# A change to a kernel

A Trainium2 kernel in raw Bass. Each change is traced through the code before it is run; then its result is given, and at the end why.

## The inputs

From the reference program:

~~~python
D_MODEL = 1024
BATCH = 1
SEQ = 512
DEPTH = 1
EPS = 1e-6
MLA_HEADS = 8
MLA_Q_LORA = 256
MLA_KV_LORA = 256
MLA_NOPE = 64
MLA_ROPE = 32
MLA_V = 64
MLA_QK = MLA_NOPE + MLA_ROPE
MLA_W = MLA_HEADS * MLA_V
ROPE_THETA = 10000.0
Q_BLOCK = 128
DN_HEADS = 8
DN_DK = 64
DN_DV = 64
DN_KW = DN_HEADS * DN_DK
DN_VW = DN_HEADS * DN_DV
DN_CONV = 5
DN_CHUNK = 64
MEM_TOKENS = 256
MEM_HEADS = 4
MEM_HD = 128
MEM_W = MEM_HEADS * MEM_HD
N_BRANCH = 3
D_FF = -(-8 * D_MODEL // (3 * 256)) * 256
IN_SIZES = (MLA_Q_LORA, MLA_KV_LORA, MLA_ROPE,
            DN_KW, DN_KW, DN_VW, DN_VW,
            2 * DN_HEADS, 2 * DN_HEADS,
            MEM_W,
            N_BRANCH * D_MODEL)
IN_COLS = sum(IN_SIZES)
kernel_name = "hybrid_mla_gdn_mem_encoder"
_drawn_inputs = setup_inputs
def setup_inputs(seed: int = 0) -> dict:
    key = jax.random.key(seed)
    ks = iter(jax.random.split(key, 40))
    f32 = jnp.float32
    nrm = lambda shape, fan_in: jax.random.normal(next(ks), shape, f32) * (fan_in ** -0.5)
    gain = lambda shape: 1.0 + 0.02 * jax.random.normal(next(ks), shape, f32)
    L = DEPTH
    x = jax.random.normal(next(ks), (BATCH, SEQ, D_MODEL), f32)
    mem = jax.random.normal(next(ks), (BATCH, MEM_TOKENS, D_MODEL), f32)
    positions = (jnp.arange(SEQ, dtype=jnp.int32)[None, :]
                 + jax.random.randint(next(ks), (BATCH, 1), 0, 4096, dtype=jnp.int32))
    a_log = jnp.log(jax.random.uniform(next(ks), (L, 2, DN_HEADS), f32, 1.0, 16.0))
    dt = jnp.exp(jax.random.uniform(next(ks), (L, 2, DN_HEADS), f32,
                                    float(np.log(1e-3)), float(np.log(1e-1))))
    dt_bias = dt + jnp.log(-jnp.expm1(-dt))
    return {
        "x": x,
        "mem": mem,
        "positions": positions,
        "norm_mix": gain((L, D_MODEL)),
        "w_in": nrm((L, D_MODEL, IN_COLS), D_MODEL),
        "mla_q_norm": gain((L, MLA_Q_LORA)),
        "mla_w_uq": nrm((L, MLA_Q_LORA, MLA_HEADS * MLA_QK), MLA_Q_LORA),
        "mla_kv_norm": gain((L, MLA_KV_LORA)),
        "mla_w_ukv": nrm((L, MLA_KV_LORA, MLA_HEADS * (MLA_NOPE + MLA_V)), MLA_KV_LORA),
        "dn_conv": nrm((L, DN_CONV, 2 * DN_KW + DN_VW), DN_CONV),
        "dn_a_log": a_log,
        "dn_dt_bias": dt_bias,
        "dn_out_norm": gain((L, DN_DV)),
        "mem_norm": gain((L, D_MODEL)),
        "mem_w_kv": nrm((L, D_MODEL, 2 * MEM_W), D_MODEL),
        "w_branch_mla": nrm((L, MLA_W, D_MODEL), MLA_W),
        "w_branch_dn": nrm((L, DN_VW, D_MODEL), DN_VW),
        "w_branch_mem": nrm((L, MEM_W, D_MODEL), MEM_W),
        "w_out": nrm((L, D_MODEL, D_MODEL), D_MODEL),
        "norm_ffn": gain((L, D_MODEL)),
        "ffn_w_gate_up": nrm((L, D_MODEL, 2 * D_FF), D_MODEL),
        "ffn_w_down": nrm((L, D_FF, D_MODEL), D_FF),
        "final_norm": gain((D_MODEL,)),
    }
def setup_inputs(seed=0):
    import zlib
    import numpy as np
    out = dict(_drawn_inputs(seed))
    spreads = {}
    factors = {'norm_mix': 4.131,
     'mla_q_norm': 21.451,
     'mla_kv_norm': 23.465,
     'dn_out_norm': 24.93,
     'mem_norm': 29.369,
     'norm_ffn': 13.97,
     'final_norm': 22.575}
    for name, (base, spread) in spreads.items():
        noise = np.random.default_rng([zlib.crc32(name.encode()), seed]).standard_normal(out[name].shape)
        drawn = base * np.exp(spread * noise) if base else spread * noise
        out[name] = __import__('jax').numpy.asarray(drawn.astype(out[name].dtype))
    for name, factor in factors.items():
        out[name] = (out[name] * factor).astype(out[name].dtype)
    return out
~~~

## The kernel

This version passes the check below. Parts that the changes do not touch are left out, as marked.

~~~python
from contextlib import ExitStack
import concourse.bass as bass
from concourse import mybir
import numpy as np
F32 = mybir.dt.float32
F32R = mybir.dt.float32r
BF16 = mybir.dt.bfloat16
I32 = mybir.dt.int32
ALU = mybir.AluOpType
ACT = mybir.ActivationFunctionType
AX = mybir.AxisListType
P = 128
SEQ, D = 512, 1024
NT, KD = SEQ // P, D // P
MEM = 256
NM = MEM // P
EPS = 1e-6
H, NOPE, ROPE, DV = 8, 64, 32, 64
QK = NOPE + ROPE
LORA = 256
MH, MHD = 4, 128
DK = 64
# ... lines 23 to 27 left out
CHUNKS = SEQ // 64
BLOCK = 16
# ... lines 30 to 37 stand in the diff
PI_C = float(np.float32(TWO_PI - PI_A - PI_B))
# ... lines 39 to 61 left out
def weight_blocks(w_in, w_uq, w_ukv, w_mem, w_br, w_out, w_gu, w_dn):
    def rows(w, c0, n, k0=0, k=KD):
        return w[k0 * P:(k0 + k) * P, c0:c0 + n].rearrange("(k p) n -> p k n", p=P)
# ... lines 65 to 93 left out
def psum_uses():
# ... lines 95 to 98 left out
    def turn(key, banks):
        n = ring.get(banks, 0)
        ring[banks] = n + 1
        use(key, banks[n % len(banks)])
    low, high, every = (0, 1, 2, 3), (4, 5, 6, 7), tuple(range(8))
# ... lines 104 to 124 left out
    def attention(name, heads, score_banks):
        for n in range(NT * heads):
            turn((name, "S", n), score_banks)
        for n in range(NT * heads):
            turn((name, "PT", n), (4, 5))
        for t in range(NT):
            turn((name, "O", t), (6, 7))
# ... lines 132 to 151 stand in the diff
        turn(("Df", kind, g, p), banks)
        turn(("Db", kind, g, p), banks)
    def both(kind, g, banks=high):
# ... lines 155 to 159 left out
    for n in range(NT * H):
        if n % H == 2 and n > H:
# ... lines 162 to 174 stand in the diff
            elif i == 2:
# ... lines 176 to 186 stand in the diff
            for p in range(2):
                turn(("P1", g, s, p), turning)
# ... lines 189 to 235 left out
def hybrid_encoder_kernel(nc, tables, x, mem, positions, norm_mix, w_in, mla_q_norm, mla_w_uq, mla_kv_norm,
# ... lines 237 to 247 left out
    RAW = 3
    ctx = ExitStack()
    with ctx:
# ... lines 251 to 260 left out
        KB = 1024
        ident = put("ident", [P, P])
# ... lines 263 to 266 left out
        block_t = put("block_t", [P, 128])
# ... lines 268 to 286 left out
        rstd = put("rstd", [P, 64])
# ... lines 288 to 305 left out
        def v(name, shape, kb, dt=F32):
# ... lines 307 to 313 stand in the diff
        table_in = v("table_in", [P, MASKS, P], 80)
# ... lines 315 to 319 left out
        v_mla = v("v_mla", [P, NT, 512], 64)
# ... lines 321 to 325 left out
        mv_tok = v("mv_tok", [P, NM, 512], 100)
# ... lines 327 to 329 left out
        qT = v("qT", [QK, H, SEQ], 72)
# ... lines 331 to 343 stand in the diff
        state_g = v("state_g", [P, 2, 4, P], 20)
# ... lines 345 to 349 left out
        in_ring = lambda name, shape, kb, dt=F32: at(name, shape, dt, ring + kb * KB)
# ... lines 351 to 355 left out
        Zcomp = in_ring("Zcomp", [P, NT, H, BLOCK], 20)
        dec_up = in_ring("dec_up", [P, 2, 4, P], 24)
        dec_lo = in_ring("dec_lo", [P, 2, 4, P], 28)
# ... lines 359 to 364 stand in the diff
        oT_hi = v("oT_hi", [P, 3, 4, SEQ], 56, F32R)
        oT_lo = v("oT_lo", [P, 3, 4, SEQ], 80, F32R)
        sig = v("sig", [P, 6, SEQ], 32)
        part = v("part", [P, 2, SEQ], 44)
# ... lines 369 to 380 left out
        def sem(name):
            return ctx.enter_context(nc.semaphore(name))
# ... lines 383 to 407 left out
        q_roped = sem("q_roped")
        qT_ready = sem("qT_ready")
        k_copied = sem("k_copied")
        k_placed = sem("k_placed")
        kT_ready = sem("kT_ready")
# ... lines 413 to 417 left out
        rowq_ready = sem("rowq_ready")
# ... lines 419 to 425 stand in the diff
        block_masked = sem("block_masked")
        inverse_ready = sem("inverse_ready")
# ... lines 428 to 435 left out
        kb_ready = sem("kb_ready")
# ... lines 437 to 457 left out
        def bank(key, parts=P, cols=512):
            return psum[0:parts, uses[key][0], 0:cols]
        def claim(pe, key):
            b, n = uses[key]
            if n > 0:
                pe.wait_ge(bank_free[b], n)
        def filled(eng, key):
            b, n = uses[key]
            eng.wait_ge(bank_full[b], n + 1)
        def released(eng, key):
            b, n = uses[key]
            eng.wait_ge(bank_free[b], n + 1)
        def full(key):
            return bank_full[uses[key][0]]
        def free(key):
            return bank_free[uses[key][0]]
# ... lines 474 to 492 left out
        def heads(ap, n=DK):
            return ap.unsqueeze(2).broadcast_to([P, ap.shape[1], n])
# ... lines 495 to 506 left out
        def _(sp):
# ... lines 508 to 539 left out
            for n, (name, sources, k, width) in enumerate(blocks):
# ... lines 541 to 553 left out
                dst = w_raw[n % RAW][:, 0:k * width].rearrange("p (k n) -> p k n", k=k)
# ... lines 555 to 564 left out
        def _(pool):
# ... lines 566 to 578 left out
            pool.dma_start(mem_tok[:, :, :], mem[0].rearrange("(t p) d -> p t d", p=P)).then_inc(mem_landed, 16)
            link_n = [0]
            def link(ins):
                link_n[0] += 1
                ins.then_inc(pool_done, 1)
                pool.wait_ge(pool_done, link_n[0])
            def rotate(xh, n, cb, sb, scratch, done, count):
# ... lines 586 to 588 left out
                for dst, half, table in ((t[0], lo_, cb), (t[1], hi_, sb), (t[2], lo_, sb)):
                    link_n[0] += 1
                    pool.tensor_tensor(dst, half, table, ALU.mult).then_inc(pool_done, 1)
                link(pool.tensor_tensor(t[3], hi_, cb, ALU.mult))
                link(pool.tensor_tensor(lo_, t[0], t[1], ALU.subtract))
                pool.tensor_tensor(hi_, t[2], t[3], ALU.add).then_inc(done, 1)
# ... lines 595 to 599 left out
            for t in range(NT):
                released(pool, ("uqA", t))
                released(pool, ("uqB", t))
                qh = qk_tok[:, t % 2, :].rearrange("p (h n) -> p h n", n=QK)[:, :, NOPE:QK]
# ... lines 604 to 615 stand in the diff
                    if g > 0:
                        filled(pool, ("kbt", g - 1, d))
                    pool.tensor_tensor(kb_tok[:, d, :].rearrange("p (h n) -> p h n", n=DK),
                                       k_tok[:, t, :].rearrange("p (h n) -> p h n", n=DK),
                                       heads(neg_beta[:, col(t, d):col(t, d) + 8]), ALU.mult).then_inc(kb_ready, 1)
# ... lines 621 to 626 left out
            def join(g, p):
# ... lines 628 to 630 left out
                pool.tensor_tensor(lt, lt, dec_lo[:, p, :, :], ALU.add).then_inc(lt_ready, 1)
            def split_blocks(q):
                pool.wait_ge(blocks_in[q], 16)
                if q > 0:
                    pool.wait_ge(inverse_ready, q)
# ... lines 636 to 656 left out
            def scan_inputs(g):
                for d in range(2):
# ... lines 659 to 662 left out
                    pool.tensor_tensor(rv, v_tok[:, t, :].rearrange("p (h n) -> p h n", n=DV),
                                       heads(dg[:, 3, col(t, d):col(t, d) + 8]), ALU.mult).then_inc(vb_ready, 1)
            def scan_states(g):
# ... lines 666 to 676 stand in the diff
            for g in range(NT):
# ... lines 678 to 683 left out
                if g == 2:
# ... lines 685 to 693 stand in the diff
            for p in range(2):
# ... lines 695 to 702 stand in the diff
                    if s < LEVELS - 1:
# ... lines 704 to 727 left out
        def _(pe):
# ... lines 729 to 810 left out
            def attention(name, nh, nk, q_of, k_of, v_of, width, beside=lambda n: None):
                total = NT * nh
                cols = nk * P
                def scores(n):
# ... lines 815 to 817 left out
                    pe.matmul(bank(key, P, cols), q_of(h)[:, t * P:(t + 1) * P], k_of(h), start=True,
                              stop=True).then_inc(full(key), 1)
                def turn(n):
                    key = (name, "PT", n)
                    released(pe, (name, "S", n))
                    claim(pe, key)
                    for k in range(nk):
                        m = pe.transpose(bank(key)[:, k * P:(k + 1) * P], p_tok[:, n % 2, k * P:(k + 1) * P], ident[:, :])
                    m.then_inc(full(key), 1)
                def values(n):
# ... lines 828 to 835 left out
                    m.then_inc(full(key) if h == nh - 1 else pv_done, 1)
                def rows(t):
                    key = (name, "oT", t)
                    claim(pe, key)
                    released(pe, (name, "O", t))
                    for k in range(4):
                        m = pe.transpose(bank(key)[:, k * P:(k + 1) * P], o_row[:, k * P:(k + 1) * P], ident[:, :])
# ... lines 843 to 848 stand in the diff
# ... lines 849 to 851 left out
                    if n % nh == min(2, nh - 1) and n > nh:
# ... lines 853 to 862 stand in the diff
                by_token(("uqB", t), ("uq", 0), 512, 768, cT_hi, cT_lo, t, k_n=2)
            def up_kv(t):
                by_token(("kvA", t), ("ukv", 0), 0, 512, cT_hi, cT_lo, t, k_n=2, k0=2)
                by_token(("kvB", t), ("ukv", 0), 512, 1024, cT_hi, cT_lo, t, k_n=2, k0=2)
            def head_T(which, t, ready):
                pe.wait_ge(ready, t + 1)
                for g in range(2):
                    key = (which, t, g)
                    claim(pe, key)
                    for j in range(4):
                        h = 4 * g + j
                        m = pe.transpose(bank(key, QK)[:, j * P:(j + 1) * P], qk_tok[:, t % 2, h * QK:(h + 1) * QK],
                                         ident[:, :])
                    m.then_inc(full(key), 1)
            def to_tokens(t, pt):
                key = ("tok", t, pt)
                claim(pe, key)
# ... lines 880 to 899 stand in the diff
                pe.wait_ge(rowq_ready, 1)
                key = ("rows",)
# ... lines 902 to 914 stand in the diff
                    key = ("kbt", g, d)
                    claim(pe, key)
                    pe.wait_ge(kb_ready, 2 * g + d + 1)
                    for j in range(4):
                        m = pe.transpose(bank(key)[:, j * P:(j + 1) * P], kb_tok[:, d, j * P:(j + 1) * P], ident[:, :])
                    m.then_inc(full(key), 1)
            def decay(kind, g, p):
                pe.wait_ge(rows_ready, 3)
                for d, key in ((0, ("Df", kind, g, p)), (1, ("Db", kind, g, p))):
                    claim(pe, key)
                    q = slice(32 * tile_of(g, d), 32 * tile_of(g, d) + 32)
                    pe.matmul(bank(key), lhs_rows[q, d, :], rhs_rows[q, d, p, :, :].rearrange("p j n -> p (j n)"), start=True,
                              stop=True).then_inc(full(key), 1)
            def pairs(kind, g, d):
# ... lines 929 to 933 left out
                for j in range(4):
                    for p in range(2):
                        key = (kind, g, d, p)
                        half = slice(64 * p, 64 * p + 64)
                        rhs = kbT[half, d, j, :] if kind == "G" else dnT[half, j, t * P:(t + 1) * P]
                        m = pe.matmul(bank(key)[:, j * P:(j + 1) * P], dnT[half, 4 + j, t * P:(t + 1) * P], rhs, start=True,
                                      stop=True)
# ... lines 941 to 955 stand in the diff
                    elif i == 2:
                        scaled_keys(g)
                    else:
                        if (g, i) == (0, 3):
# ... lines 960 to 966 stand in the diff
                    key = ("X1", g, p)
                    claim(pe, key)
# ... lines 969 to 971 left out
                    m.then_inc(full(key), 1)
            def level_first(g, s):
                for p in range(2):
# ... lines 975 to 983 left out
                    m.then_inc(full(key), 1)
# ... lines 985 to 1041 left out
            def scan_outputs(g):
                for d in range(2):
# ... lines 1044 to 1051 left out
                    m.then_inc(full(key), 1)
            def scan_update(g):
                for d in range(2):
# ... lines 1055 to 1061 left out
                    m.then_inc(full(key), 1)
# ... lines 1063 to 1069 left out
                by_feature(("z", k), ("z", k // 2), k % 2 * P, hT_hi, hT_lo)
# ... lines 1071 to 1076 stand in the diff
                        start_sum(g)
# ... lines 1078 to 1179 left out
        def _(act):
            link_n = [0]
            def link(ins):
                link_n[0] += 1
                ins.then_inc(act_done, 1)
                act.wait_ge(act_done, link_n[0])
            def A(o, i, f=ACT.Copy, **kw):
                return nc.scalar.activation(o, i, f, **kw)
# ... lines 1188 to 1287 left out
            for i in range(4):
                prep(after(("mkv", i)))
                for j in range(2):
                    if i < 2:
                        key, dst, sc = ("mk", 2 * i + j), mkT[:, 2 * i + j, :], MHD ** -0.5
                    else:
                        key, dst, sc = ("mv", i - 2, j), mv_tok[:, j, 256 * (i - 2):256 * (i - 2) + 256], 1.0
# ... lines 1295 to 1297 left out
            def attention(name, nh, nk, base_n, dst, beside=lambda n: None):
                cols = nk * P
                for n in range(NT * nh):
                    t, h = divmod(n, nh)
                    key = (name, "S", n)
                    act.wait_ge(max_ready, base_n + n + 1)
                    if n >= 2:
                        filled(act, (name, "PT", n - 2))
                    if h == 0 and t >= 2:
                        released(act, (name, "O", t - 2))
                    ins = A(p_tok[:, n % 2, 0:cols], bank(key, P, cols), ACT.Exp, bias=smax[:, n % 4:n % 4 + 1],
                            accum_out=ssum[:, t % 2, h:h + 1])
                    ins.then_inc(free(key), 1)
# ... lines 1311 to 1317 stand in the diff
                ins = A(dst[:, :, t * P:(t + 1) * P], bank(key).rearrange("p (k n) -> p k n", k=4))
                ins.then_inc(free(key), 1)
            act.wait_ge(gc_ready, 1)
            link(A(dg[:, 4, :], dg[:, 0, :], ACT.Exp))
# ... lines 1322 to 1327 stand in the diff
                    key = (which, t, g)
# ... lines 1329 to 1365 stand in the diff
                    filled(act, key)
# ... lines 1367 to 1371 left out
            def gap(kind, g, p):
# ... lines 1373 to 1376 left out
                A(dec[:, p, :, :], bank(key).rearrange("p (h n) -> p h n", h=4), ACT.Relu, scale=-1.0).then_inc(free(key), 1)
            def decayed(kind, g, p):
                released(act, ("Db", kind, g, p))
# ... lines 1380 to 1396 stand in the diff
                    if i < 2:
# ... lines 1398 to 1405 stand in the diff
                    key = ("X1", g, p)
# ... lines 1407 to 1420 left out
                    A(r_tok[:, d, :], bank(key)).then_inc(free(key), 1)
# ... lines 1422 to 1427 stand in the diff
                    if s < LEVELS - 1:
# ... lines 1429 to 1523 left out
        def _(dve):
            link_n = [0]
            def link(ins):
                link_n[0] += 1
                ins.then_inc(dve_done, 1)
                dve.wait_ge(dve_done, link_n[0])
# ... lines 1530 to 1635 left out
            def attention(name, nh, nk, pv_before, beside=lambda n: None):
                cols = nk * P
                width = 512 // nh
                def top(n):
                    filled(dve, (name, "S", n))
                    if n >= 4:
                        released(dve, (name, "S", n - 4))
                    dve.tensor_reduce(smax[:, n % 4:n % 4 + 1], bank((name, "S", n), P, cols), AX.X, ALU.max,
                                      negate=True).then_inc(max_ready, 1)
                def turned(n):
                    key = (name, "PT", n)
                    filled(dve, key)
                    if n >= 2:
                        if (n - 2) % nh == nh - 1:
                            filled(dve, (name, "O", (n - 2) // nh))
                        else:
                            dve.wait_ge(pv_done, pv_before + (n - 2) // nh * (nh - 1) + (n - 2) % nh + 1)
                    ins = dve.tensor_copy(pT[:, n % 2, 0:cols], bank(key, P, cols))
                    ins.then_inc(free(key), 1)
                def divide(t):
                    key = (name, "O", t)
                    filled(dve, key)
                    first = 0 if name == "mem" else NT
                    link(dve.reciprocal(rinv[:, t % 2, 0:nh], ssum[:, t % 2, 0:nh]))
                    if first + t > 0:
                        prev = (name, "oT", t - 1) if t else ("mem", "oT", NT - 1)
                        filled(dve, prev)
                    ins = tt(o_row[:, :].rearrange("p (h n) -> p h n", n=width),
                             bank(key).rearrange("p (h n) -> p h n", n=width), heads(rinv[:, t % 2, 0:nh], width), ALU.mult)
                    ins.then_inc(free(key), 1)
                top(0)
# ... lines 1667 to 1672 stand in the diff
                    beside(n)
                divide(NT - 1)
# ... lines 1675 to 1686 left out
            for t in range(NT):
                for pt in range(2):
                    n = 2 * t + pt
                    released(dve, ("tok", t, pt))
                    dve.tensor_reduce(small[:, 0, pt * 32 + t * 8:pt * 32 + t * 8 + 8],
                                      square2[:, n % 2, :].rearrange("p (h n) -> p h n", n=DK), AX.X,
                                      ALU.add).then_inc(sq_ready, 1)
            dve.wait_ge(sq_ready, 2 * NT)
            rsqrt("qk", slice(0, 64), 1.0, rstd[:, :])
            dve.tensor_scalar(rstd[:, 0:32], rstd[:, 0:32], DK ** -0.5, None, ALU.mult).then_inc(rstd_dn, 1)
# ... lines 1697 to 1710 left out
            for t in range(NT):
# ... lines 1712 to 1715 left out
                dst = qk_tok[:, t % 2, :].rearrange("p (h n) -> p h n", n=QK)
# ... lines 1717 to 1755 left out
            diag = flat.rearrange("p (i s) -> p i s", s=BLOCK + 1)
# ... lines 1757 to 1788 stand in the diff
            def block_joined(q):
                link(dve.memset(diag[:, BLOCK:2 * BLOCK, 0:1], 0.0))
                square_of = lambda a: a.rearrange("p (i k) -> p i k", i=BLOCK)
                tt(square_of(block_in[:, :]), square_of(block_fb[:, 0, 0:256]),
# ... lines 1793 to 1803 stand in the diff
                            gap("L", g, p)
                        elif i == 3:
                            upper(g, p)
                        elif i == 4:
# ... lines 1808 to 1824 stand in the diff
                for p in range(2):
# ... lines 1826 to 1893 left out
            def scan_update(g):
                for d in range(2):
# ... lines 1896 to 1899 left out
                    for p in range(2):
                        h = slice(64 * p, 64 * p + 64)
                        src, dst = quad(key)[h, :, h], state[h, d, :, h]
# ... lines 1903 to 1909 left out
            for g in range(NT):
# ... lines 1911 to 1913 left out
                for s in range(FIRST, LEVELS):
# ... lines 1915 to 1927 left out
                    if s == 5:
                        gap("A", g, 1)
                        if last > 0:
# ... lines 1931 to 1943 stand in the diff
                if last >= 0:
# ... lines 1945 to 1952 stand in the diff
# ... lines 1953 to 1955 left out
            for t in range(NT):
                dve.wait_ge(o_squared, t + 1)
                dve.tensor_reduce(small[:, 0, t * 8:t * 8 + 8], square2[:, t % 2, :].rearrange("p (h n) -> p h n", n=DV),
                                  AX.X, ALU.add).then_inc(sq_ready, 1)
            prep(("gate", 0, 0))
            dve.wait_ge(sq_ready, 3 * NT)
# ... lines 1962 to 1965 left out
            for t in range(NT):
                ov = o_tok[:, t, :].rearrange("p (h n) -> p h n", n=DV)
                tt(ov, ov, heads(rstd[:, 32 + t * 8:32 + t * 8 + 8]), ALU.mult).then_inc(o_norm, 1)
# ... lines 1969 to 2078 left out
~~~

## The check

Each version is built for the chip and then run in the instruction-level simulator with its race detector on. The run must end, and the outputs must be finite and agree with the reference within bounds. A version can fail by a data race, a semaphore race, a deadlock, NaN or inf, wrong values, a read of memory that it has not written, or a refusal by the build. The simulator fills memory that was never written with NaN and refuses most reads of bytes that still belong to an earlier tile. The race detector takes semaphore waits and drains, with what follows from them, as order. Queue order serves between TensorE's matmuls and transposes, except in the row-tile case below; on another engine it does not order a compute instruction's write after an earlier compute instruction's read, whatever the distance. It also counts as data races, when nothing orders them, two engines on one PSUM bank and 32-partition quadrant, reads included; two matmuls from different row tiles of one tiling mode into one bank and quadrant; and two Pool instructions in which different Q7 cores both read or both write the same 16 partitions, the cores being counted from each operand's start partition. A wait on an engine's compute instruction covers its earlier compute instructions. Most reads of SBUF or PSUM bytes last written under another tensor's name are refused, padding included.

## Change 1, to the kernel above

~~~diff
--- before.py
+++ after.py
@@ -30,8 +30,9 @@
 FIRST = 4
 SPAN = LEVELS - FIRST
 MASKS = 1 + 2 * SPAN
-PREP0 = 5
-INVERT0 = 21
+PREP0 = 1
+VALUES0 = PREP0 + 5 * NT
+INVERT0 = 16
 TWO_PI = 2 * np.pi
 PI_A = 6.28125
 PI_B = float(np.float32(round((TWO_PI - PI_A) * 2 ** 19) / 2 ** 19))
@@ -132,20 +133,24 @@
     attention("mem", MH, (0, 1, 2))
     for t in range(NT):
         turn(("mem", "oT", t), (3,))
-    for t in range(NT + 1):
-        if t < NT:
-            turn(("uqA", t), low)
-            turn(("uqB", t), low)
-            for part in range(2):
-                turn(("tok", t, part), high)
-        if t > 0:
-            for g in range(2):
-                turn(("qT", t - 1, g), high)
+    def heads(which, t):
+        for g in range(2):
+            turn((which, t, g), high)
+    for t in range(NT):
+        turn(("uqA", t), low)
+        turn(("uqB", t), low)
+        for part in range(2):
+            turn(("tok", t, part), high)
+        if t > 1:
+            heads("qT", t - 2)
     for t in range(NT):
         turn(("kvA", t), low)
         turn(("kvB", t), low)
-        for g in range(2):
-            turn(("kT", t, g), high)
+        heads("qT" if t < 2 else "kT", (t + 2) % NT)
+    heads("kT", 2)
+    for k in range(3):
+        turn(("kT4", k), high)
+    heads("kT", 3)
     attention("mla", H, (0, 1))
     turning = (2, 3)
     def decay(kind, g, p, banks):
@@ -162,13 +167,8 @@
             turn(("mla", "oT", n // H - 1), turning)
         if n == 0:
             turn(("rows",), turning)
-        elif n < 3:
-            for t in (2 * n - 2, 2 * n - 1):
-                turn(("tok", t, 2), turning)
-        elif n < PREP0:
-            for k in (2 * n - 6, 2 * n - 5):
-                turn(("kT4", k), turning)
-        elif n < PREP0 + 5 * NT:
+            turn(("kT4", 3), turning)
+        elif n < VALUES0:
             g, i = divmod(n - PREP0, 5)
             if i < 2:
                 decay("L", g, i, turning)
@@ -176,11 +176,15 @@
                 both("kbt", g, turning)
             else:
                 pairs("G", g, i - 3, turning)
-    turn(("mla", "oT", NT - 1), turning)
+        elif n < VALUES0 + 2:
+            for t in (2 * (n - VALUES0), 2 * (n - VALUES0) + 1):
+                turn(("tok", t, 2), turning)
     for g in range(NT):
         last = g - 1
         for p in range(2):
             turn(("X1", g, p), turning)
+        if g == 0:
+            turn(("mla", "oT", NT - 1), turning)
         for p in range(2):
             use(("Zc", g, p), p)
         for s in range(FIRST, LEVELS):
@@ -307,7 +311,7 @@
             return at(name, shape, dt, v0 + int(kb * KB))
         dnT = v("dnT", [P, CT, SEQ], 0)
         zT = v("zT", [P, 4, SEQ], 24)
-        oT_mla = v("oT_mla", [P, 4, SEQ], 32)
+        oT_mla = v("oT_mla", [P, 4, SEQ], 48)
         oT_mem = v("oT_mem", [P, 4, SEQ], 40)
         x_tok = v("x_tok", [P, NT, D], 56)
         square = v("square", [P, D], 92)
@@ -331,13 +335,10 @@
         kT = v("kT", [QK, H, SEQ], 88)
         qk_tok = v("qk_tok", [P, 2, H * QK], 24)
         rope_x = at("rope_x", [P, 4, 128], F32, v0 + 30 * KB)
-        k_raw = v("k_raw", [P, NT, 512], 32)
-        k_tok = v("k_tok", [P, NT, 512], 48)
+        k_tok = v("k_tok", [P, NT, 512], 32)
         v_tok = v("v_tok", [P, NT, 512], 56)
         o_tok = v("o_tok", [P, NT, 512], 64)
         square2 = v("square2", [P, 2, 512], 88)
-        kb_tok = v("kb_tok", [P, 2, 512], 16)
-        block_p = v("block_p", [P, 1024], 20)
         row_mid = v("row_mid", [P, 2, P], 104)
         rowq = v("rowq", [P, 2, NT, 32], 105)
         state = v("state", [P, 2, 4, P], 16)
@@ -359,6 +360,8 @@
         T1 = in_ring("T1", [P, 2, 4, P], 40)
         Zs = in_ring("Zs", [P, 2, 4, P], 44)
         rhs_rows = in_ring("rhs_rows", [P, 2, 2, 4, P], 48, F32R)
+        kb_tok = in_ring("kb_tok", [P, 2, 512], 40)
+        block_p = [in_ring("block_p0", [P, 1024], 44), v("block_p1", [P, 1024], 20)]
         block_n = nc.dram_tensor("block_n", (NT, H, P // BLOCK, BLOCK, BLOCK), F32, kind="Internal").ap()
         block_x = nc.dram_tensor("block_x", (NT, H, P // BLOCK, BLOCK, BLOCK), F32, kind="Internal").ap()
         oT_dn = v("oT_dn", [P, 4, SEQ], 0)
@@ -419,7 +422,7 @@
         nb_ready = sem("nb_ready")
         tok_ready = sem("tok_ready")
         sq_ready = sem("sq_ready")
-        k_raw_copied = sem("k_raw_copied")
+        k_copied_tok = sem("k_copied_tok")
         lt_ready = sem("lt_ready")
         blocks_out = [sem(f"blocks_out{g}") for g in range(NT)]
         blocks_in = [sem(f"blocks_in{q}") for q in range(2)]
@@ -604,12 +607,11 @@
                 cb, sb = (c[:, t, :].unsqueeze(1).broadcast_to([P, H, ROPE // 2]) for c in (cos, sin))
                 rotate(qh, H, cb, sb, rope_x, q_roped, t + 1)
             pool.wait_ge(rstd_dn, 1)
-            pool.wait_ge(k_raw_copied, NT)
+            pool.wait_ge(k_copied_tok, NT)
+            for t in range(NT):
+                kv_ = k_tok[:, t, :].rearrange("p (h n) -> p h n", n=DK)
+                pool.tensor_tensor(kv_, kv_, heads(rstd[:, 32 + t * 8:32 + t * 8 + 8]), ALU.mult).then_inc(tok_ready, 1)
             filled(pool, ("kvB", NT - 1))
-            for t in range(NT):
-                shown = lambda buf: buf[:, t, :].rearrange("p (h n) -> p h n", n=DK)
-                sc = heads(rstd[:, 32 + t * 8:32 + t * 8 + 8])
-                pool.tensor_tensor(shown(k_tok), shown(k_raw), sc, ALU.mult).then_inc(tok_ready, 1)
             def scale_keys(g):
                 for d in range(2):
                     t = tile_of(g, d)
@@ -666,11 +668,10 @@
                 for d in range(2):
                     t = tile_of(g, d)
                     if 0 < g < NT - 1:
+                        pool.wait_ge(inverse_ready, 2)
                         released(pool, ("KV", g - 1, d))
                         sv, gv = (b[:, d, :, :].rearrange("p j (u n) -> p (j u) n", u=2) for b in (state, state_g))
                         pool.tensor_tensor(gv, sv, heads(egl[:, col(t, d):col(t, d) + 8]), ALU.mult).then_inc(sg_ready, 1)
-            for t in range(NT):
-                released(pool, ("tok", t, 2))
             pool.wait_ge(tok_ready, NT)
             pool.wait_ge(nb_ready, 1)
             scale_keys(0)
@@ -685,9 +686,8 @@
                     split_blocks(0)
                 for p in range(2):
                     join(g, p)
-            for d in range(2):
-                filled(pool, ("kbt", NT - 1, d))
-            pool.wait_ge(kb_ready, 2 * NT)
+            for t in range(NT):
+                released(pool, ("tok", t, 2))
             pool.memset(state[:, :, :, :], 0.0).then_inc(state_zero, 1)
             for p in range(2):
                 first_inverse(0, p)
@@ -695,8 +695,6 @@
                 first_chosen(0, p)
             split_blocks(1)
             filled(pool, ("mla", "S", NT * H - 1))
-            for t in range(NT):
-                released(pool, ("tok", t, 2))
             scan_inputs(0)
             for g in range(NT):
                 for s in range(FIRST, LEVELS):
@@ -843,6 +841,7 @@
                     m.then_inc(full(key), 1)
                 scores(0)
                 scores(1)
+                beside(-1)
                 for n in range(total):
                     turn(n)
                     if n + 2 < total:
@@ -853,10 +852,10 @@
                         rows(n // nh - 1)
                     beside(n)
                 values(total - 1)
-                rows(NT - 1)
+                return rows
             released(pe, ("mv", 1, NM - 1))
             attention("mem", MH, NM, lambda h: mqT[:, h, :], lambda h: mkT[:, h, :],
-                      lambda k, h: mv_tok[:, k, h * MHD:(h + 1) * MHD], MHD)
+                      lambda k, h: mv_tok[:, k, h * MHD:(h + 1) * MHD], MHD)(NT - 1)
             need(("uq", 0))
             def up_q(t):
                 by_token(("uqA", t), ("uq", 0), 0, 512, cT_hi, cT_lo, t, k_n=2)
@@ -880,20 +879,31 @@
                 for j in range(4):
                     m = pe.transpose(bank(key)[:, j * P:(j + 1) * P], dnT[:, 4 * pt + j, t * P:(t + 1) * P], ident[:, :])
                 m.then_inc(full(key), 1)
+            def turn_keys(k):
+                key = ("kT4", k)
+                claim(pe, key)
+                for t in range(NT):
+                    pe.wait_ge(tok_ready, t + 1)
+                    m = pe.transpose(bank(key)[:, t * P:(t + 1) * P], k_tok[:, t, k * P:(k + 1) * P], ident[:, :])
+                m.then_inc(full(key), 1)
             pe.wait_ge(dnT_ready, CT)
-            for t in range(NT + 1):
-                if t < NT:
-                    up_q(t)
-                    for pt in range(2):
-                        to_tokens(t, pt)
-                if t > 0:
-                    head_T("qT", t - 1, q_roped)
+            for t in range(NT):
+                up_q(t)
+                for pt in range(2):
+                    to_tokens(t, pt)
+                if t > 1:
+                    head_T("qT", t - 2, q_roped)
             need(("ukv", 0))
-            for t in range(NT + 1):
-                if t < NT:
-                    up_kv(t)
-                if t > 0:
-                    head_T("kT", t - 1, k_placed)
+            for t in range(NT):
+                up_kv(t)
+                if t < 2:
+                    head_T("qT", t + 2, q_roped)
+                else:
+                    head_T("kT", t - 2, k_placed)
+            head_T("kT", 2, k_placed)
+            for k in range(3):
+                turn_keys(k)
+            head_T("kT", 3, k_placed)
             released(pe, ("qT", NT - 1, 1))
             released(pe, ("kT", NT - 1, 1))
             def turn_rows():
@@ -902,13 +912,6 @@
                 claim(pe, key)
                 for d in range(2):
                     m = pe.transpose(bank(key)[:, d * P:(d + 1) * P], rowq[:, d, :, :].rearrange("p t r -> p (t r)"), ident[:, :])
-                m.then_inc(full(key), 1)
-            def turn_keys(k):
-                key = ("kT4", k)
-                claim(pe, key)
-                for t in range(NT):
-                    pe.wait_ge(tok_ready, t + 1)
-                    m = pe.transpose(bank(key)[:, t * P:(t + 1) * P], k_tok[:, t, k * P:(k + 1) * P], ident[:, :])
                 m.then_inc(full(key), 1)
             def scaled_keys(g):
                 for d in range(2):
@@ -941,15 +944,10 @@
                         if j == 3:
                             m.then_inc(full(key), 1)
             def beside_attention(n):
-                if n == 0:
+                if n == -1:
                     turn_rows()
-                elif n < 3:
-                    for t in (2 * n - 2, 2 * n - 1):
-                        to_tokens(t, 2)
-                elif n < PREP0:
-                    for k in (2 * n - 6, 2 * n - 5):
-                        turn_keys(k)
-                elif n < PREP0 + 5 * NT:
+                    turn_keys(3)
+                elif PREP0 <= n < VALUES0:
                     g, i = divmod(n - PREP0, 5)
                     if i < 2:
                         decay("L", g, i)
@@ -960,7 +958,10 @@
                             for k in range(4):
                                 released(pe, ("kT4", k))
                         pairs("G", g, i - 3)
-            attention("mla", H, NT, lambda h: qT[:, h, :], lambda h: kT[:, h, :],
+                elif VALUES0 <= n < VALUES0 + 2:
+                    for t in (2 * (n - VALUES0), 2 * (n - VALUES0) + 1):
+                        to_tokens(t, 2)
+            turn_out = attention("mla", H, NT, lambda h: qT[:, h, :], lambda h: kT[:, h, :],
                       lambda k, h: v_mla[:, k, h * DV:(h + 1) * DV], DV, beside_attention)
             def first_inverse(g):
                 for p in range(2):
@@ -1071,6 +1072,8 @@
             for g in range(NT):
                 last = g - 1
                 first_inverse(g)
+                if g == 0:
+                    turn_out(NT - 1)
                 for s in range(FIRST, LEVELS):
                     level_first(g, s)
                     if s == 4:
@@ -1311,7 +1314,6 @@
                     if h == min(4, nh - 1) and t > 0:
                         out_T(name, t - 1, dst)
                     beside(n)
-                out_T(name, NT - 1, dst)
             def out_T(name, t, dst):
                 key = (name, "oT", t)
                 filled(act, key)
@@ -1322,6 +1324,7 @@
             link(A(edec[:, :], dg[:, 5, :], ACT.Exp))
             A(egl[:, :], dg[:, 1, :], ACT.Exp).then_inc(gc_ready, 1)
             attention("mem", MH, NM, 0, oT_mem)
+            out_T("mem", NT - 1, oT_mem)
             prep(("ukv", 0))
             def heads_T(which, dst, t, ready):
                 for g in range(2):
@@ -1329,37 +1332,46 @@
                     filled(act, key)
                     ins = A(dst[:, 4 * g:4 * g + 4, t * P:(t + 1) * P], bank(key, QK).rearrange("p (h n) -> p h n", h=4))
                     ins.then_inc(free(key), 1)
-            for t in range(NT + 1):
-                if t < NT:
-                    if t >= 2:
-                        filled(act, ("qT", t - 2, 1))
-                    for key, c0, c1 in ((("uqA", t), 0, 512), (("uqB", t), 512, 768)):
-                        filled(act, key)
-                        ins = A(qk_tok[:, t % 2, c0:c1], bank(key, P, c1 - c0), scale=QK ** -0.5)
-                        ins.then_inc(free(key), 1)
-                    for pt in range(2):
-                        key = ("tok", t, pt)
-                        filled(act, key)
-                        if pt == 1:
-                            A(k_raw[:, t, :], bank(key)).then_inc(k_raw_copied, 1)
-                        n = 2 * t + pt
-                        if n >= 2:
-                            act.wait_ge(sq_ready, n - 1)
-                        A(square2[:, n % 2, :], bank(key), ACT.Square).then_inc(free(key), 1)
-                if t > 0:
-                    heads_T("qT", qT, t - 1, qT_ready)
+            for t in range(NT):
+                if t >= 2:
+                    filled(act, ("qT", t - 2, 1))
+                for key, c0, c1 in ((("uqA", t), 0, 512), (("uqB", t), 512, 768)):
+                    filled(act, key)
+                    ins = A(qk_tok[:, t % 2, c0:c1], bank(key, P, c1 - c0), scale=QK ** -0.5)
+                    ins.then_inc(free(key), 1)
+                for pt in range(2):
+                    key = ("tok", t, pt)
+                    filled(act, key)
+                    if pt == 1:
+                        A(k_tok[:, t, :], bank(key)).then_inc(k_copied_tok, 1)
+                    n = 2 * t + pt
+                    if n >= 2:
+                        act.wait_ge(sq_ready, n - 1)
+                    A(square2[:, n % 2, :], bank(key), ACT.Square).then_inc(free(key), 1)
+                if t > 1:
+                    heads_T("qT", qT, t - 2, qT_ready)
             root("qk", small[:, 2, :], small[:, 1, :])
             act.wait_ge(sq_ready, 2 * NT)
-            for t in range(NT + 1):
-                if t < NT:
-                    for i, nm in enumerate(("kvA", "kvB")):
-                        key = (nm, t)
-                        filled(act, key)
-                        kvh = bank(key).rearrange("p (h n) -> p h n", n=128)
-                        A(v_mla[:, t, 256 * i:256 * i + 256].rearrange("p (h n) -> p h n", n=DV),
-                          kvh[:, :, NOPE:128]).then_inc(k_copied, 1)
-                if t > 0:
-                    heads_T("kT", kT, t - 1, kT_ready)
+            for t in range(NT):
+                for i, nm in enumerate(("kvA", "kvB")):
+                    key = (nm, t)
+                    filled(act, key)
+                    kvh = bank(key).rearrange("p (h n) -> p h n", n=128)
+                    A(v_mla[:, t, 256 * i:256 * i + 256].rearrange("p (h n) -> p h n", n=DV),
+                      kvh[:, :, NOPE:128]).then_inc(k_copied, 1)
+                if t < 2:
+                    heads_T("qT", qT, t + 2, qT_ready)
+                else:
+                    heads_T("kT", kT, t - 2, kT_ready)
+            heads_T("kT", kT, 2, kT_ready)
+            def turned_normed(k):
+                key = ("kT4", k)
+                filled(act, key)
+                A(dnT[:, 4 + k, :], bank(key)).then_inc(free(key), 1)
+            for k in range(3):
+                turned_normed(k)
+            heads_T("kT", kT, 3, kT_ready)
+            turned_normed(3)
             def turned_keys(g):
                 for d in range(2):
                     key = ("kbt", g, d)
@@ -1380,17 +1392,12 @@
                 A(dec[:, p, :, :], dec[:, p, :, :], ACT.Exp).then_inc(dec_ready, 1)
             def beside_attention(n):
                 m = n - 1
-                if m in (1, 2):
-                    for t in (2 * m - 2, 2 * m - 1):
+                if VALUES0 <= m < VALUES0 + 2:
+                    for t in (2 * (m - VALUES0), 2 * (m - VALUES0) + 1):
                         key = ("tok", t, 2)
                         filled(act, key)
                         A(v_tok[:, t, :], bank(key)).then_inc(free(key), 1)
-                elif 2 < m < PREP0:
-                    for k in (2 * m - 6, 2 * m - 5):
-                        key = ("kT4", k)
-                        filled(act, key)
-                        A(dnT[:, 4 + k, :], bank(key)).then_inc(free(key), 1)
-                elif PREP0 <= m < PREP0 + 5 * NT:
+                elif PREP0 <= m < VALUES0:
                     g, i = divmod(m - PREP0, 5)
                     if 0 < i < 3:
                         decayed("L", g, i - 1)
@@ -1398,8 +1405,6 @@
                         gap("L", g, i)
                     elif i == 2:
                         turned_keys(g)
-            filled(act, ("kvB", NT - 1))
-            act.wait_ge(tok_ready, NT)
             attention("mla", H, NT, NT * MH, oT_mla, beside_attention)
             def first_sum(g):
                 for p in range(2):
@@ -1422,6 +1427,8 @@
             for g in range(NT):
                 last = g - 1
                 first_sum(g)
+                if g == 0:
+                    out_T("mla", NT - 1, oT_mla)
                 for s in range(FIRST, LEVELS):
                     if s in (5, 6):
                         decayed("A", g, s - 5)
@@ -1667,6 +1674,8 @@
                 for n in range(NT * nh):
                     if n + 1 < NT * nh:
                         top(n + 1)
+                    if n == 0:
+                        beside(-1)
                     turned(n)
                     if n % nh == 1 and n > nh:
                         divide(n // nh - 1)
@@ -1757,32 +1766,43 @@
             def block_parts(b):
                 corner = flat.rearrange("p (m s) -> p m s", s=34 * b)[:, :, 0:32 * b].rearrange("p m (i w) -> p m i w", w=BLOCK)
                 return corner[:, :, 0:b, 0:b], corner[:, :, 0:b, b:2 * b], corner[:, :, b:2 * b, b:2 * b]
-            def block_terms(b, left, right):
+            def block_terms(q, b, left, right):
                 m = 16 // b
                 each = right.rearrange("p m j k -> p m k j")
                 if b == 8:
-                    terms = block_p[:, :].rearrange("p (m i k j) -> p m i k j", m=m, i=b, k=b)
+                    terms = block_p[q][:, :].rearrange("p (m i k j) -> p m i k j", m=m, i=b, k=b)
                     for n in range(m):
                         ins = tt(terms[:, n], left[:, n].unsqueeze(2).broadcast_to([P, b, b, b]),
                                  each[:, n].unsqueeze(1).broadcast_to([P, b, b, b]), ALU.mult)
                 else:
-                    terms = block_p[:, 0:m * b ** 3].rearrange("p (i m k j) -> p m i k j", m=m, i=b, k=b)
+                    terms = block_p[q][:, 0:m * b ** 3].rearrange("p (i m k j) -> p m i k j", m=m, i=b, k=b)
                     for n in range(b):
                         ins = tt(terms[:, :, n], left[:, :, n].unsqueeze(2).broadcast_to([P, m, b, b]), each, ALU.mult)
                 link(ins)
                 return terms
-            def block_right(b):
+            def block_right_terms(q, b):
                 x11, n12, x22 = block_parts(b)
-                block_terms(b, n12, x22)
-                link(dve.tensor_reduce(block_t[:, 0:16 * b], block_p[:, 0:16 * b * b].rearrange("p (a j) -> p a j", j=b), AX.X, ALU.add))
-            def block_left(b):
+                block_terms(q, b, n12, x22)
+            def block_right_sums(q, b):
+                link(dve.tensor_reduce(block_t[:, 0:16 * b], block_p[q][:, 0:16 * b * b].rearrange("p (a j) -> p a j", j=b), AX.X, ALU.add))
+            def block_left_terms(q, b):
                 x11, n12, x22 = block_parts(b)
                 order = "p (m i k) -> p m i k" if b == 8 else "p (i m k) -> p m i k"
-                terms = block_terms(b, x11, block_t[:, 0:16 * b].rearrange(order, m=16 // b, i=b))
+                block_terms(q, b, x11, block_t[:, 0:16 * b].rearrange(order, m=16 // b, i=b))
+            def block_left_sums(q, b):
+                x11, n12, x22 = block_parts(b)
+                order = "p (m i k j) -> p m i k j" if b == 8 else "p (i m k j) -> p m i k j"
+                terms = block_p[q][:, 0:16 * b * b].rearrange(order, m=16 // b, i=b, k=b)
                 for n in range(16 // b if b == 8 else b):
                     one = (slice(None), n) if b == 8 else (slice(None), slice(None), n)
                     ins = dve.tensor_reduce(n12[one], terms[one], AX.X, ALU.add)
                 link(ins)
+            def block_right(q, b):
+                block_right_terms(q, b)
+                block_right_sums(q, b)
+            def block_left(q, b):
+                block_left_terms(q, b)
+                block_left_sums(q, b)
             def block_ones(q):
                 dve.wait_ge(block_masked, 2 * q + 2)
                 link(dve.memset(diag[:, :, 0:1], 1.0))
@@ -1793,11 +1813,12 @@
                    square_of(block_fb[:, 1, 0:256]).rearrange("p i k -> p k i"), ALU.add).then_inc(inverse_ready, 1)
             def beside_attention(n):
                 m = n - 1
-                if m == 0:
+                if n == -1:
                     rows_split()
+                elif n == 0:
                     for d in range(2):
                         rows_spread(d)
-                elif PREP0 <= m < PREP0 + 5 * NT:
+                elif PREP0 <= m < VALUES0:
                     g, i = divmod(m - PREP0, 5)
                     for p in range(2):
                         if i == p:
@@ -1808,17 +1829,22 @@
                             lower(g, p)
                 if n == INVERT0:
                     block_ones(0)
-                    block_right(2)
-                    block_left(2)
+                    block_right(0, 2)
                 elif n == INVERT0 + 1:
-                    block_right(4)
+                    block_left(0, 2)
                 elif n == INVERT0 + 2:
-                    block_left(4)
+                    block_right(0, 4)
                 elif n == INVERT0 + 3:
-                    block_right(8)
-                elif n == INVERT0 + 5:
-                    block_left(8)
+                    block_left(0, 4)
+                elif n == INVERT0 + 6:
+                    block_right_terms(0, 8)
                 elif n == INVERT0 + 7:
+                    block_right_sums(0, 8)
+                elif n == INVERT0 + 8:
+                    block_left_terms(0, 8)
+                elif n == INVERT0 + 9:
+                    block_left_sums(0, 8)
+                elif n == INVERT0 + 10:
                     block_joined(0)
             attention("mla", H, NT, NT * (MH - 1), beside_attention)
             def scores(g, d):
@@ -1931,13 +1957,18 @@
                             scan_queries(last)
                     if g == 0 and s == 4:
                         block_ones(1)
-                        block_right(2)
-                        block_left(2)
+                        block_right(1, 2)
+                        block_left(1, 2)
                     if g == 0 and s == 5:
-                        block_right(4)
-                        block_left(4)
+                        block_right(1, 4)
+                        block_left(1, 4)
                     if g == 0 and s == 6:
-                        block_right(8)
+                        block_right_terms(1, 8)
+                    if g == 1 and s == 4:
+                        block_left_terms(1, 8)
+                    if g == 1 and s == 5:
+                        block_left_sums(1, 8)
+                        block_joined(1)
                     if g == NT - 1 and s == 6:
                         prep(("z", 0))
                 inverse_done(g)
@@ -1945,8 +1976,7 @@
                     scan_update(last)
                 scores(g, 1)
                 if g == 0:
-                    block_left(8)
-                    block_joined(1)
+                    block_right_sums(1, 8)
             scan_keys(NT - 1)
             scan_queries(NT - 1)
             prep(("z", 1))
~~~

### Trace

1. Hunks in order.
- Constants: `PREP0` 5→1, `VALUES0`=21, `INVERT0` 21→16.
- `psum_uses`: qT two tiles late, kT interleaved, kT4 0–2 in `high`, kT4 3 and tok 2 in `turning`, last mla oT after X1 of g=0.
- Map: `oT_mla` 32→48, `k_raw` gone, `k_tok` 48→32, `kb_tok` to ring 40, `block_p` split into ring 44 and v 20.
- Semaphore `k_raw_copied` becomes `k_copied_tok`.
- Pool: in-place normalise of `k_tok`, `inverse_ready` wait before `state_g`, waits moved at the memset.
- PE: `beside(-1)`, `return rows`, new transpose order.
- ACT: matching order.
- DVE: `beside(-1)`, split block steps, `block_joined(1)` moved to g=1, s=5.

2. PSUM order, first phase. The `high` ring gives tok0 7,4; tok1 5,6; tok2 7,4; qT0 5,6; tok3 7,4; qT1 5,6; qT2 7,4; qT3 5,6; kT0 7,4; kT1 5,6; kT2 7,4; kT4 0–2 on 5,6,7; kT3 on 4,5. PE issues `up_q`, `to_tokens`, `head_T("qT", t - 2)`, then `up_kv` with `t + 2` or `t - 2`, kT 2, `turn_keys(0..2)`, kT 3: the same order. ACT drains in that order.

3. Can ACT's `filled(act, ("qT", t - 2, 1))` deadlock at t=2? PE needs low 0,1 (t=0, already drained), high 7,4 (tok0, drained) and 5,6 (tok1, drained at t=1), plus `q_roped`≥1 from Pool. None needs ACT's t=2 work. At t=3, qT1 needs 5,6 from ACT's `heads_T("qT", qT, 0, ...)`, issued at the end of t=2. No cycle.

4. Attention order. PE `beside(-1)` uses rows then kT4 3, as the table's n=0 does. Work for n=1..20 is five steps per g, and n=21,22 give tok 2. At n=10,18,26 PE turns out oT before `beside(n)`, as in the table. X1 of g=0 precedes oT 3 in both. DVE runs `rows_split` at n=0 before `turned(0)`, spreads after it, and PE's `rows_ready`≥3 first arises at n=1. ACT takes kT4 3 before its first Exp; PE issues it straight after `scores(1)`. These pieces agree.

5. `k_tok`, 4·512·4 = 8 KiB, occupies 32..40, where `k_raw` was. ACT writes it and increments `k_copied_tok`; Pool waits for 4, multiplies in place and increments `tok_ready`; PE waits for `tok_ready` up to 4. RAW and WAW are ordered. `oT_mla` at 48..56 ends where `v_tok` begins, and `oT_mem` ends at 48. The later `sig` covers 32..44, now over `k_tok`, not `oT_mla`; the waits before `sig` are left out.

6. Does removing `filled(pool, ("kbt", NT - 1, d))` expose `state`? `kb_tok` left v 16, so `state` now covers `dnT` rows 8,9, which tok 2 reads. Pool waits `released(pool, ("tok", t, 2))` directly before the memset, so the bytes are safe. That release also follows PE n=22, past kbt 3 at n=18, and so orders later Pool work after PE's last `kb_tok` reads.

7. Is ring 40..44 free for `kb_tok`? Pool issues `scale_keys(0)` after `filled(pool, ("kvB", NT - 1))`, which covers all uq and ukv matmuls. `T1` also sits at ring 40; the instructions that use it are in left-out lines.

8. `block_p1`, 4 KiB at v 20..24, lies on `dnT` rows 10,11 and `state_g`. DVE's first write follows scores made after PE n=22. `state_g` is written after the added `pool.wait_ge(inverse_ready, 2)`. That count comes at DVE g=1, s=5, while KV of group 0, awaited next, is released at the end of DVE g=1; the added wait is no later than the following one. Where Pool or SP waits for the second inverse as data is left out.

9. Block steps: for b=8 the terms, m=2, i=k=j=8, fill 1024 floats, and the sums read `0:16*b*b` = 1024. `block_t` takes 128 columns. Each terms and sums step ends in `link`. `block_left_sums` rebuilds the same rearrange as `block_terms`. Values are unchanged.

10. `INVERT0`=16: DVE's `block_ones(0)` waits for Pool's `split_blocks(0)` in Pool g=2. Its L inputs for g=0,1 end at DVE n=11, and kbt 2 is issued at PE n=13. Both precede DVE n=16, so the printed dependences close.

11. `qk_tok` is doubled by `t % 2`. Formerly every qT transpose preceded `up_kv(0)` on PE, so any wait on a kv bank covered them. Now `up_kv(0)` precedes `head_T("qT", 2)`, which reads slot 0, and `up_kv(1)` precedes `head_T("qT", 3)`, slot 1. DVE writes k into `dst = qk_tok[:, t % 2, :]` for t=0,1. Does a kv wait still order that write after the q reads? No: `filled(("kvA", 0))` or `k_copied`≥2 says nothing of qT 2. An explicit wait on ("qT", t + 2, 1) would. The lines just before `dst` are left out, and the diff adds nothing there, so whether such a wait already stood cannot be read.

12. If that wait stands, does it block? qT 2 needs banks 7,4, and qT 3 needs 5,6, freed by ACT after tok3 and qT1. kv 0 and kv 1 take low 0..3 without DVE's new releases. It would not block.

13. Legality: Pool touches only SBUF. ACT reads PSUM and writes fp32 SBUF. The new tensors reuse existing bytes. `out_T` is defined before its first call.

14. Weighing: every bank order and moved buffer that can be followed closes. The riskiest new access is DVE's k write into `qk_tok` beside the later qT 2 and qT 3 transposes, a possible data race; next is the late second inverse. No printed line proves either fails. The closest printed closing lines are the added `inverse_ready` wait for `state_g` and the tok 2 wait for `state`. The forecast is a pass, with the `qk_tok` race as the main doubt.

Verdict before the run: it passes the check (chance of passing: 57 in 100).

### Result

The version deadlocked.

~~~text
DeadlockException: Deadlock detected!
simulate(): machine quiescent with 5 timeline(s) still parked — deadlock:
  Core 0: PE waits for ACT, ACT waits for PE.
  Core 0: PE is stuck at I-2630 (EventSemaphore, just before kernel.py:922): bank_free3 (Sem111) is 36 and must be >= 37. ACT I-7290 (Activation, kernel.py:1190) would add 1, but comes 1 instruction after I-7289, where ACT is stuck; 45 more instructions would add to it.
  Core 0: ACT is stuck at I-7289 (EventSemaphore, just before kernel.py:1190): bank_full3 (Sem103) is 37 and must be >= 38. PE I-2634 (Matmult, kernel.py:922) would add 1, but comes 4 instructions after I-2630, where PE is stuck; 45 more instructions would add to it.
  Core 0: SP is stuck at I-242 (DMACopy, kernel.py:524): lt_ready (Sem163) is 6 and must be >= 8. PL I-577 (TensorTensor, kernel.py:633) would add 1, but comes 1 instruction after I-576, where PL is stuck; 1 more instruction would add to it.
  Core 0: DVE is stuck at I-8643 (EventSemaphore, just before kernel.py:1660): bank_full5 (Sem105) is 29 and must be >= 30. PE I-2640 (Matmult, kernel.py:823) would add 1, but comes 9 instructions after I-2630, where PE is stuck; 37 more instructions would add to it.
  Core 0: PL is stuck at I-576 (EventSemaphore, just before kernel.py:633): bank_free2 (Sem110) is 39 and must be >= 40. ACT I-7303 (Activation, kernel.py:1190) would add 1, but comes 9 instructions after I-7289, where ACT is stuck; 43 more instructions would add to it.
~~~

## Trying a fix

PE and ACT wait on each other over bank 3: ACT wants its 38th fill, PE the 37th release before making it. In `turning`, `oT` 0 at n=10 flips the parity, so at n=18 `oT` 1 takes bank 3, `("kbt", 3, 0)` bank 2 and `("kbt", 3, 1)` bank 3. `PREP0` = 1 puts kbt 3 at n=18; with 5 it fell on n=22. ACT's `beside(19)` has m=18 and runs `turned_keys(3)`, yet `out_T` of `oT` 1 runs only at h=4, n=20. A repair must release `oT` 1 before `beside(19)`. Taking h=3 does so and keeps the new schedule and the bank table. At n=10 the pair is G, which ACT does not drain; n=26 has no side work. For `mem`, `min(3, 3)` equals `min(4, 3)`.

~~~diff
--- before.py
+++ after.py
@@ -1312,5 +1312,5 @@
                             accum_out=ssum[:, t % 2, h:h + 1])
                     ins.then_inc(free(key), 1)
-                    if h == min(4, nh - 1) and t > 0:
+                    if h == min(3, nh - 1) and t > 0:
                         out_T(name, t - 1, dst)
                     beside(n)
~~~

At ACT n=19 `out_T` now precedes `turned_keys(3)`. It waits for PE's `rows(1)` at n=18, which needs DVE's `divide(1)` at n=17; neither needs ACT's n=19, so the cycle opens. Bank counts and tensors stay as they are, and `oT_mla` at 48 only gets its writes one head earlier. The remaining risks lie in what the deadlock hid: the reused ring bytes of `kb_tok` and `block_p`, and the late second inverse. A pass is likelier than not. Chance of passing: 76 in 100.

The patched version passed the check.

The run bears out the cycle, and the patch opens it with no wait added; the patched version was not run on a chip. `out_T` for tiles 0 to 2 moves one head earlier and no part of the change is given up. The table's definitions of `both` and `pairs` are left out; that each takes two turns of the ring is read from PE's loops, and bank 3 in the message agrees. Two sentences overstate: "n=26 has no side work", yet DVE runs `block_joined(0)` there; and "A repair must release", though moving the oT's turn in the table and on PE could also break the cycle.

## Why change 1 failed

A bank ring is safe only if each engine that empties it reaches a bank's earlier use before it waits for the later one. The three turns at n=18 give the oT and `("kbt", 3, 1)` one bank, and ACT's `out_T` came after its lagged `turned_keys(3)`.

Before the change n=18 was `divmod(13, 5)` = (2, 3), for which ACT's `beside_attention` drains nothing. By the code, the waits form a cycle independent of timing, so a chip would hang too (not run).

The trace in hindsight. Step 4 stopped short. It checked that "At n=10,18,26 PE turns out oT before `beside(n)`, as in the table", compared PE and DVE, and ended "These pieces agree"; ACT was followed only as far as its first Exp. That ACT drains the ring in PE's order was assumed. Testing m=10 and m=18 against the printed `h == min(4, nh - 1)` would have given `pairs`, which ACT does not drain, and kbt 3, which it does.

Step 6 even wrote "kbt 3 at n=18" without setting it beside the oT. Step 14's claim that every bank order that can be followed closes was therefore false.

The doubt of step 11 about `qk_tok` did not come true: the patched version leaves those lines as they were and passed the race detector, so the ordering holds there in the simulator.

To carry over. When a change shifts work slots against a shared ring of PSUM banks, list per slot the order in which each draining engine empties the banks, with its lag, and compare it, bank by bank, with the issue order, within a slot and across the slots that the lag spans.
